# A change to a kernel

A Trainium2 kernel in raw Bass. Each change is traced through the code before it is run; then its result is given, and at the end why.

## The inputs

From the reference program:

~~~python
D_MODEL = 1024
BATCH = 1
SEQ = 256
DEPTH = 2
HEAD_DIM = 64
D_RNN = D_MODEL // 2
H_RNN = D_RNN // HEAD_DIM
RNN_BLOCK = D_RNN // H_RNN
CONV_W = 4
RG_C = 8.0
H_FOX = (D_MODEL // 2) // HEAD_DIM
FOX_W = H_FOX * HEAD_DIM
H_SB = D_MODEL // HEAD_DIM
SB_W = H_SB * HEAD_DIM
D_FF = 11 * D_MODEL // 4
Q_BLOCK = 128
RMS_EPS = 1e-6
N_EVEN = (DEPTH + 1) // 2
N_ODD = DEPTH // 2
HY_IN = 2 * D_RNN + 3 * FOX_W + H_FOX
HY_MIX = D_RNN + FOX_W
GRID_W = 64
CTX_LEN = 256
A_HEADS = 8
A_KV_HEADS = 2
A_WINDOW = 128
A_BLOCK = 128
B_HEADS = 8
NA_ROWS = 8
NA_COLS = 16
QA_W = A_HEADS * HEAD_DIM
KVA_W = A_KV_HEADS * HEAD_DIM
QKVB_W = B_HEADS * HEAD_DIM
EVEN_SPLITS = (QA_W, QA_W + KVA_W, QA_W + 2 * KVA_W, QA_W + 2 * KVA_W + QKVB_W, QA_W + 2 * KVA_W + 2 * QKVB_W)
EVEN_IN = QA_W + 2 * KVA_W + 3 * QKVB_W
EVEN_OUT = (A_HEADS + B_HEADS) * HEAD_DIM
C_HEADS = 16
C_Q_RANK = 384
C_KV_RANK = 256
C_NOPE = 64
C_ROPE = 32
C_V = 64
C_IN = C_Q_RANK + C_KV_RANK + C_ROPE
def setup_inputs(seed=0):
    out = dict(first_inputs(seed))
    for name, value in second_inputs(seed + 1).items():
        if name != "x":
            out[name + "_2"] = value
    return out
def setup_inputs(seed=0):
    import zlib
    import numpy as np
    out = dict(_drawn_inputs(seed))
    spreads = {}
    factors = {'rg_conv_b': 2.921,
     'rg_gate_b': 8.0,
     'fox_qk_norm': 4.707,
     'norm_mix_2': 8.0,
     'a_q_norm_2': 8.0,
     'a_k_norm_2': 8.0,
     'a_sink_2': 8.0,
     'b_q_norm_2': 8.0,
     'b_k_norm_2': 8.0,
     'b_rpb_2': 8.0,
     'o_qa_norm_2': 8.0,
     'o_kva_norm_2': 7.807,
     'o_qn_nope_2': 8.0,
     'o_qn_rope_2': 8.0,
     'o_kn_nope_2': 8.0,
     'o_kn_rope_2': 8.0}
    for name, (base, spread) in spreads.items():
        noise = np.random.default_rng([zlib.crc32(name.encode()), seed]).standard_normal(out[name].shape)
        drawn = base * np.exp(spread * noise) if base else spread * noise
        out[name] = jnp.asarray(drawn.astype(out[name].dtype))
    for name, factor in factors.items():
        out[name] = (out[name] * factor).astype(out[name].dtype)
    return out
~~~

## The kernel

This version passes the check below. Parts that the changes do not touch are left out, as marked.

~~~python
from contextlib import ExitStack
import numpy as np
import concourse.bass as bass
from concourse import mybir
ALU = mybir.AluOpType
ACT = mybir.ActivationFunctionType
F32 = mybir.dt.float32
F32R = mybir.dt.float32r
AX_X = mybir.AxisListType.X
P = 128
D = 1024
DC = D // P
T = 256
TJ = 2 * T
HD = 64
# ... lines 16 to 20 left out
EPS = 1e-6
NEG = -1e30
SLOT = 16 * P
MQ, MR = 96, 32
# ... lines 25 to 40 left out
SEL_W = 78
LSEL_W = SEL_W + 92 + 3 * 64
# ... lines 43 to 50 left out
def build(nc, ap):
    with ExitStack() as ctx:
        def sb(name, shape, dt=F32):
            return ctx.enter_context(nc.sbuf_tensor(name, shape, dt))
        def sem(name):
            return ctx.enter_context(nc.semaphore(name))
        x = sb("x_res", [P, DC, TJ])
        h_both = sb("h_both", [P, 2, DC, TJ], F32R)
        hh, hl = h_both[:, 0, :, :], h_both[:, 1, :, :]
        raw = [sb(f"raw{i}", [P, SLOT]) for i in range(2)]
        wh = [sb(f"w_hi{i}", [P, SLOT], F32R) for i in range(2)]
        wl = [sb(f"w_lo{i}", [P, SLOT], F32R) for i in range(2)]
# ... lines 63 to 69 stand in the diff
        ada_part = sb("ada_part", [P, 64])
        ARENA = 4 * 16384
        at = int(nc.sbuf_usable_end) // 64 * 64 - ARENA - 64
# ... lines 73 to 78 stand in the diff
        n_acc, n_root, n_inv, n_add = (n_blk[:, k * T:(k + 1) * T] for k in range(2, 6))
        ffn_gl, ffn_ul = n_sq[:, 0, :], n_sq[:, 1, :]
        st_small = sb("step_small", [P, 64])
        e_tmp = sb("rope_tmp", [P, T])
        creg = nc.alloc_sbuf_tensor_at("const_region", [P, 2800], F32, offset=creg_at)
        creg_r = nc.alloc_sbuf_tensor_at("const_region_r", [P, 2800], F32R, offset=creg_at)
        mod_part = sb("mod_part", [P, 4])
        raw_a = nc.alloc_sbuf_tensor_at("raw_ada", [P, SLOT], F32, offset=raw_at)
        ya_hi = nc.alloc_sbuf_tensor_at("y_high", [P, 4, TJ], F32R, offset=raw_at)
# ... lines 88 to 94 stand in the diff
            def __init__(self, tile):
                self.tile, self.n = tile, 0
# ... lines 97 to 136 left out
        e_qk, a_v, b_v = ca(13, TJ), ca(4, P), ca(4, 512)
        b_bias = ca(2, 8, T)
# ... lines 139 to 144 stand in the diff
        st_p, st_pt = cst(4, TJ), cst(4, TJ)
        h_sq = scr[:, 0:2 * TJ].rearrange("p (a b) -> p a b", a=2)
        e_sq = n_blk[:, 0:2 * TJ].rearrange("p (a b) -> p a b", a=2)
        e_row = n_blk[:, 2 * TJ:3 * TJ]
        cc = Carve(creg)
        e_sel, e_bsel, cos_a, sin_a, rot_a = cc(SEL_W), cc(13, P), cc(T), cc(T), cc(P)
        NCE = cc.n
        e_bsel_cols = slice(SEL_W, SEL_W + 13 * P)
        e_bsel_r = creg_r[:, e_bsel_cols].rearrange("p (a b) -> p a b", a=13)
        e_row_r = n_blk_r[:, 2 * TJ:3 * TJ]
        e_at = lambda k: k if k < 5 else k - 5
        e_sel_of = lambda k: e_sel[:, 14 - 2 * e_at(k):78 - 2 * e_at(k)]
        cm = Carve(arena)
        l_qn, l_qr, l_kn, l_kr, l_v = cm(8, T), cm(4, T), cm(8, TJ), cm(TJ), cm(4, 1024)
        NL = 3 * T + 2 * TJ
# ... lines 160 to 178 stand in the diff
        b_t = scr[:, 3072:4096].rearrange("p (a b) -> p a b", a=4)
        NORMS = [dict(layer=0, which=0, name="norm_mix", cols=slice(T, TJ), slot=0, adds=7, r_bank=6,
                      items=[(c, 1) for c in range(DC)],
                      sq=[scr[:, 1792 + T * n:1792 + T * n + T] for n in range(2)], acc=scr[:, 2304:2304 + T]),
                 dict(layer=0, which=0, name="norm_mix", cols=slice(0, T), slot=0, adds=7, r_bank=6,
                      items=[(c, 0) for c in range(DC)], sq=[n_sq[:, n, :] for n in range(2)], acc=n_acc),
# ... lines 185 to 202 left out
        lat_loaded = [sem(f"lat_loaded{i}") for i in range(4)]
        ctx_loaded = sem("ctx_loaded")
# ... lines 205 to 210 stand in the diff
        n_turned = sem("n_turned")
        scaled_a = sem("scaled_a")
        g_hi_done = sem("g_hi_done")
        phase_loaded = [sem(f"phase_loaded{i}") for i in range(4)]
# ... lines 215 to 227 left out
        bank_free = sem("bank_free")
# ... lines 229 to 247 left out
        e_rooted, e_row_done, sel_made = sem("e_rooted"), sem("e_row_done"), sem("sel_made")
        e_bias_ready, e_roped = sem("e_bias_ready"), sem("e_roped")
# ... lines 250 to 358 left out
        def hybrid_dve_order():
            steps = list(hybrid_order())
            at = steps.index(("proj", 4))
# ... lines 362 to 380 left out
        N_EVEN_STEPS = 24
        E_STEPS = even_steps()
        def even_order():
            def unit(n):
                yield "a", n
                yield "b", n
# ... lines 387 to 394 left out
            yield "spread", 4
            yield "spread", 0
            yield from unit(8)
            yield "rope", 4
# ... lines 399 to 404 stand in the diff
            for n in range(9, 15):
                for half in "ab":
# ... lines 407 to 409 left out
                    yield from smalls.get((n, half), ())
                    yield "slot", k
# ... lines 412 to 420 stand in the diff
            yield "b", 17
            yield "spread", 6
            yield "spread", 10
            later = {14: 7, 15: 11, 17: 8, 18: 12}
            q = 0
            for k in range(14, N_EVEN_STEPS + 3):
                yield "slot", k
                if k in later:
                    yield "spread", later[k]
                if k in (15, 16, 18, 19, 21, 22, 23, 24):
                    yield "out", q
# ... lines 432 to 437 stand in the diff
        def latent_order():
# ... lines 439 to 491 left out
        LAT_ROOT = {"v": 3, "q": 4, "k": 5}
# ... lines 493 to 503 left out
        def _(sp):
            sp.dma_start(vecs[:], ap["vecs"]).then_inc(vecs_loaded, 16)
            p, off = 0, 0
            for name, n, width in weight_plan():
                panels = ap["weights"][off:off + n * P * width].rearrange("(n p w) -> n p w", p=P, w=width)
                def load(j, s, base=p, panels=panels, width=width):
                    wait(sp, lo_ready, 2 * (base + j - 1))
# ... lines 511 to 513 left out
                for j in range(first):
                    load(j, (p + j) % 2)
                    if j == 0:
# ... lines 517 to 519 left out
                        sp.dma_start(base_c[:], ap["base_c"]).then_inc(base_loaded, 16)
                    else:
                        sp.dma_start(x[:, :, T:TJ], ap["x_ctx"]).then_inc(ctx_loaded, 16)
                pairs = (n - first) // 2
# ... lines 524 to 566 left out
        def _(act):
# ... lines 568 to 575 left out
            def hi_next(rel, i, per_iter, e, w, between=None):
                base = pos.p + rel + 1
# ... lines 578 to 601 left out
            def b_root(n):
                job = NORMS[n]
                act.wait_ge(b_summed, n + 1)
                nc.scalar.activation(small[:, 16:16 + job["tiles"]].unsqueeze(2),
                                     psum[:, job["bank"]:job["bank"] + job["tiles"], 0:1], ACT.Sqrt,
                                     bias=small[:, 40:41]).then_inc(b_rooted, 1)
            def b_hi(n, items):
                job = NORMS[n]
                for i in items:
                    (c, w), g = job["items"][i], job["n_item"] + i
                    col = 48 * job["layer"] + 24 * job["which"] + c
                    act.wait_ge(b_t_made, g + 1)
                    nc.scalar.activation(hh[:, c, who_cols(w)], b_t[:, g % 4, :], ACT.Identity,
                                         bias=mods[:, col, w:w + 1]).then_inc(b_hi_made, 1)
# ... lines 616 to 678 left out
            def tell(s, out, in_, func, **kw):
                nc.scalar.activation(out, in_, func, **kw).then_inc(s, 1)
            def hybrid_slot(k):
# ... lines 682 to 686 left out
                if k < 4:
                    z = 4 * (k % 2)
                    act.wait_ge(hs_shifted, k + 1)
                    for t in range(2):
                        for m in range(2):
                            n = z + 2 * t + m
                            tell(hs_exp, st_p[:, 2 * (k % 2) + m, F_COLS[t]], psum[:, 2 + m, F_COLS[t]], ACT.Exp,
                                 bias=st_small[:, 8 + n:9 + n], accum_out=st_small[:, 16 + n:17 + n])
            def hybrid():
                unit_of = {}
                for what, k in hybrid_act_order():
# ... lines 698 to 720 left out
                    elif what == "gates":
                        for c in range(4):
                            act.wait_ge(h_gate, c + 1)
                            for g, dst in enumerate((ra, ia)):
                                tell(h_tanh, dst[:, c, :], psum[:, 2 + c, g * T:(g + 1) * T], ACT.Tanh,
                                     bias=small[:, 24 + 4 * g + c:25 + 4 * g + c], scale=0.5)
# ... lines 727 to 750 left out
                    elif what == "gelu" and k == 0:
                        act.wait_ge(bank_free, unit_of[9] + 3)
# ... lines 753 to 771 left out
            def stick_pair(k):
                if k < 8:
# ... lines 774 to 776 left out
                    for h in (2 * k, 2 * k + 1):
                        act.wait_ge(sb_e_done, 4 * k + 1 + h % 2)
                        nc.scalar.activation(sb_e[:, h % 2, :], sb_e[:, h % 2, :], ACT.Ln, bias=1.0).then_inc(sb_e_done, 1)
# ... lines 780 to 784 left out
            def step_slot(k, first, end):
                if first < k <= end:
                    act.wait_ge(st_turned, k)
                    wait(act, st_out, k - 2)
                    for m in range(2):
                        nc.scalar.activation(st_pt[:, 2 * ((k - 1) % 2) + m, :], psum[:, 4 + m, :],
                                             ACT.Copy).then_inc(st_turn_in, 1)
# ... lines 792 to 801 left out
            def even():
                sums = 0
                unit_of = {}
                for what, k in even_order():
# ... lines 806 to 820 left out
                    elif what == "sum":
                        if k == 0:
                            act.wait_ge(phase_loaded[2], 32)
                            tell(sel_made, creg_r[0:64, e_bsel_cols], creg[0:64, e_bsel_cols], ACT.Copy)
                        act.wait_ge(bank_free, unit_of[k + (k >= 5)] + 3)
# ... lines 826 to 831 stand in the diff
                                             bias=small[0:64, 40:41]).then_inc(e_rooted, 1)
# ... lines 833 to 838 stand in the diff
                        if k % 4 == 0:
                            hi_next(0, 0, 1, pos.e, SLOT)
# ... lines 841 to 843 left out
                        if k > 8:
                            act.wait_ge(bank_free, pos.u + 2)
# ... lines 846 to 848 left out
                act.wait_ge(bank_free, pos.u + 2)
                b_square(2, 7)
            def latent():
                unit_of = {}
                for what, k in latent_order():
# ... lines 854 to 873 left out
                    elif what == "sum" and k[0] not in ("cq", "kv"):
                        n = LAT_SQ[k]
                        act.wait_ge(bank_free, unit_of[k] + 3)
                        act.wait_ge(e_sq_used, EVEN_SQ + n - 2)
                        sq = e_sq[:, n % 2, :]
                        if k[0] in ("qr", "qn"):
                            sq = sq.rearrange("p (a b) -> p a b", a=2)
                        nc.scalar.activation(sq, lat_home(*k), ACT.Square).then_inc(l_sq_made, 1)
                    elif what == "root":
                        if k == "v":
# ... lines 884 to 899 stand in the diff
                    elif what == "slot":
                        step_slot(k, N_EVEN_STEPS, N_LAT)
                    elif what == "out":
# ... lines 903 to 907 left out
                        if k > 4:
                            act.wait_ge(bank_free, pos.u + 2)
# ... lines 910 to 913 left out
                act.wait_ge(bank_free, pos.u + 2)
# ... lines 915 to 941 left out
            def final_square(i, j):
                c = 2 * i + j
                if c:
                    act.wait_ge(bank_free, pos.u + c + 2)
# ... lines 946 to 955 left out
            act.wait_ge(bank_free, pos.u + 2)
# ... lines 957 to 961 left out
        def _(dve):
# ... lines 963 to 977 left out
            def lo_next(rel, i, per_iter, w=SLOT):
                base = pos.p + rel + 1
                lo(base % 2, base + per_iter * i, w)
            def lo(s, p, w):
                for n, a in enumerate((slice(0, w // 2), slice(w // 2, w))):
                    dve.wait_ge(hi_ready, 2 * p + n + 1)
                    V.tensor_tensor(wl[s][:, a], raw[s][:, a], wh[s][:, a].bitcast(F32),
                                    ALU.subtract).then_inc(lo_ready, 1)
            def lo_half(n):
                base = pos.p + 1
# ... lines 988 to 1013 left out
            def swiglu_evac(f):
                n0, ab = pos.n("unit"), 11 * f
                def low(n, j, c):
# ... lines 1017 to 1168 left out
            def stack_halves(row, row_r, turn):
                step(V.reciprocal(turn, row[0:64, :]))
                step(V.tensor_copy(row_r[0:64, :], turn))
                V.tensor_tensor(row_r[32:64, :], turn[32:64, :], row_r[32:64, :].bitcast(F32),
                                ALU.subtract).then_inc(e_row_done, 1)
# ... lines 1174 to 1460 left out
            def b_low(n, i):
# ... lines 1462 to 1464 left out
                V.scalar_tensor_tensor(hl[:, c, who_cols(w)], b_t[:, g % 4, :],
                                       mod(job["layer"], 3 * job["which"], c, w), hh[:, c, who_cols(w)].bitcast(F32),
                                       ALU.add, ALU.subtract).then_inc(hc_ready if w else hl_ready, 1)
# ... lines 1468 to 1476 left out
            def gated_unit(c, bank, e, u, layer, what, joint):
# ... lines 1478 to 1485 left out
                ins.then_inc(bank_free, 1)
# ... lines 1487 to 1519 left out
            def step_read(k):
                s = E_STEPS[k]
                if s["last"]:
# ... lines 1523 to 1528 left out
                    V.tensor_tensor(y_lo[:, s["c"], cols], o, y_hi[:, s["c"], cols].bitcast(F32),
                                    ALU.subtract).then_inc(st_y, 1)
            def step_slot(k, first, end):
                if k >= first + 3:
# ... lines 1533 to 1539 stand in the diff
                step(V.tensor_scalar(st_small[:, 57:58], vec("b_qn"), HD ** -0.5, None, ALU.mult))
                qa, qb = st_small[:, 56:57], st_small[:, 57:58]
                gains = [qa] * 4 + [vec("a_kn")] + [qb] * 4 + [vec("b_kn")] * 4
                def bias_piece(n):
                    if n == 0:
                        dve.wait_ge(phase_loaded[2], 32)
# ... lines 1546 to 1561 left out
                for what, k in even_order():
# ... lines 1563 to 1575 left out
                    elif what == "root":
                        dve.wait_ge(e_rooted, k + 1)
                        stack_halves(e_row, e_row_r, psum[0:64, 7, :])
                    elif what == "spread":
                        dve.wait_ge(gemm_done, pos.e + 1)
                        V.scalar_tensor_tensor(e_qk[:, k, :], e_qk[:, k, :], gains[k], psum[:, pos.u % 2, :], ALU.mult,
                                               ALU.mult).then_inc(bank_free, 1)
# ... lines 1583 to 1585 left out
                    elif what == "rope":
                        dve.wait_ge(gemm_done, pos.e + 1)
                        V.tensor_tensor(e_tmp[:], psum[:, pos.u % 2, 0:T], sin_a[:], ALU.mult).then_inc(bank_free, 1)
                        freed(pos.u)
                        step(V.tensor_tensor(e_qk[:, k, 0:T], e_qk[:, k, 0:T], cos_a[:], ALU.mult))
                        V.tensor_tensor(e_qk[:, k, 0:T], e_qk[:, k, 0:T], e_tmp[:], ALU.add).then_inc(e_roped, 1)
# ... lines 1592 to 1597 stand in the diff
                        if k % 4 == 0:
                            lo_next(0, 0, 1)
# ... lines 1600 to 1606 left out
            def relu2(bank, e, u, dst, fs, gn, two=False):
                dve.wait_ge(gemm_done, e)
                r, ps = mlp_r[:], psum[:, bank, :]
                if two:
                    r, ps = r.rearrange("p (a b) -> p a b", a=2), psum[:, 2:4, 0:T]
                V.tensor_scalar(r, ps, 0.0, None, ALU.max).then_inc(bank_free, 1)
                freed(u)
                V.tensor_tensor(mlp_g[:], mlp_r[:], mlp_r[:], ALU.mult).then_inc(ffn_seq, 1)
                dve.wait_ge(ffn_seq, fs + 1)
                V.tensor_copy(flat(gh, dst, 512), mlp_g[:]).then_inc(ffn_seq, 1)
                dve.wait_ge(ffn_seq, fs + 2)
                V.tensor_tensor(flat(gl, dst, 512), mlp_g[:], flat(gh, dst, 512).bitcast(F32),
                                ALU.subtract).then_inc(g_ready, 1)
                dve.wait_ge(g_ready, gn)
# ... lines 1621 to 1632 stand in the diff
                if not final:
                    cond_rows()
# ... lines 1635 to 1648 left out
            def mlp_latent():
                fb, gb = pos.n("fseq"), pos.n("g")
# ... lines 1651 to 1657 left out
                def evac_out(i, j):
                    if j % 2:
# ... lines 1660 to 1667 left out
                        V.scalar_tensor_tensor(xs, psum[:, bank, 0:T], g, xs, ALU.mult, ALU.add).then_inc(bank_free, 1)
                        freed(pos.u + k)
                stage(4, 4, 1, 2, evac_out, last=True)
            def latent():
# ... lines 1672 to 1675 left out
                dve.wait_ge(phase_loaded[3], 16)
                def taken(ins):
                    ins.then_inc(bank_free, 1)
# ... lines 1679 to 1681 left out
                for what, k in latent_order():
# ... lines 1683 to 1701 left out
                    elif what == "side" or what == "v" and k == 0:
                        dve.wait_ge(v_made, k + 1)
                        V.tensor_scalar(l_v[:, k, 0:TJ], psum[:, V_SIDE[k], :], small[:, 24 + 2 * k:25 + 2 * k], None,
                                        ALU.mult).then_inc(v_scaled, 1)
                    elif what == "v" and k > 3:
                        t, half = k % 4, k // 4
                        dve.wait_ge(gemm_done, pos.e + 1)
                        taken(V.tensor_scalar(l_v[:, t, half * TJ:(half + 1) * TJ], psum[:, bank, :],
# ... lines 1710 to 1722 stand in the diff
                            ps = ps.rearrange("p (a b) -> p a b", a=2)
                        dve.wait_ge(gemm_done, pos.e + 1)
                        taken(V.scalar_tensor_tensor(v, v, gains[k[0]], ps, ALU.mult, ALU.mult))
                    elif what == "rope":
                        if k[0] == "kr":
# ... lines 1728 to 1735 left out
                        V.tensor_tensor(v, v, t, ALU.add).then_inc(e_roped, 1)
                        dve.wait_ge(e_roped, 5 + pos.n("l_ropes", 1))
# ... lines 1738 to 1767 left out
        def _(pe):
# ... lines 1769 to 1781 left out
            def panel(rel, i, per_iter):
                base = pos.p + rel
                pe.wait_ge(lo_ready, 2 * (base + per_iter * i + 1))
                return base % 2
            def bank(u):
                pe.wait_ge(bank_free, u + 1)
# ... lines 1788 to 1843 left out
            def ffn(f):
# ... lines 1845 to 1856 left out
                gb = pos.n("g", 22) - 22
# ... lines 1858 to 1918 left out
            def unit():
                bank(pos.u)
                b = pos.u % 2
                pos.u += 1
                pos.e += 1
                return psum[:, b, :]
# ... lines 1925 to 2098 left out
            def stick():
                u0 = pos.u
                for what, k in stick_order():
                    if what == "proj":
                        s = take()
                        if k[1] < 2:
                            (two_chunks if k != (0, 0) else first_chunks)(unit(), s).then_inc(gemm_done, 1)
# ... lines 2106 to 2109 left out
                        if k == (0, 2):
                            pe.wait_ge(phase_loaded[1], 16)
# ... lines 2112 to 2142 left out
            def step_scores(k):
                s = E_STEPS[k]
                c, L, base = s["c"], s["L"], s["base"]
                wait(pe, st_exp, sum(len(v["jobs"]) for v in E_STEPS[0:k]))
                if s["kind"] == "l":
                    t = s["jobs"][0][1]
                    for m in range(2):
                        r = slice(64 * m, 64 * m + 64)
# ... lines 2151 to 2153 left out
                        ins = mm(psum[:, 2 + m, :], l_qr[r:r + 32, c // 2, t * P:(t + 1) * P], l_kr[r:r + 32, :],
                                 start=False, stop=True, tile_position=(r, 0))
# ... lines 2156 to 2171 stand in the diff
                wait(pe, st_turn_in, 2 * k)
                if k in (0, N_EVEN_STEPS):
# ... lines 2174 to 2187 left out
                tiles = range(4) if s["base"] == 0 else range(2, 4)
# ... lines 2189 to 2205 left out
            def even():
                rope_after = {}
                for what, k in even_order():
# ... lines 2209 to 2249 left out
                    elif what == "sum":
                        if k == 0:
                            pe.wait_ge(phase_loaded[2], 32)
                        if k == 5:
                            pe.wait_ge(e_row_done, 1)
# ... lines 2255 to 2258 left out
                    elif what == "spread":
                        pe.wait_ge(sel_made, 1)
# ... lines 2261 to 2264 left out
                        pe.wait_ge(e_row_done, 1 + (k >= 5))
                        mm(out, e_bsel_r[0:64, k, :], e_row_r[0:64, :], start=True, stop=True).then_inc(gemm_done, 1)
                    elif what == "rope":
                        pe.wait_ge(bank_free, rope_after[k])
# ... lines 2269 to 2281 stand in the diff
                    elif what == "out":
                        if k % 4 == 0:
# ... lines 2284 to 2286 left out
                        y_hi, y_lo = (ya_hi, ya_lo) if k < 8 else (hh, hl)
# ... lines 2288 to 2333 left out
            def latent():
                pe.wait_ge(phase_loaded[3], 16)
# ... lines 2336 to 2338 left out
                for what, k in latent_order():
# ... lines 2340 to 2369 left out
                    elif what in ("qr", "qn"):
                        if (what, k) == ("qr", 0):
                            pe.wait_ge(bank_free, pos.u + 2)
# ... lines 2373 to 2381 left out
                    elif what == "v":
                        t, half = k % 4, k // 4
                        if k in V_SIDE:
                            if k == 2:
                                pe.wait_ge(e_rooted, LAT_ROOT["q"])
                            if k == 3:
                                pe.wait_ge(e_rooted, LAT_ROOT["k"])
                        else:
                            unit_of_v[k] = pos.u
                        out, made = (psum[:, V_SIDE[k], :], v_made) if k in V_SIDE else (unit(), gemm_done)
                        tile = slice(t * P, (t + 1) * P)
                        cols = [slice(kk * D + half * TJ, kk * D + half * TJ + TJ) for kk in range(2)]
                        product(out, [(kv_of(lat_hi, kk)[:, tile], kv_of(lat_lo, kk)[:, tile], wh[s][:, cols[kk]],
                                       wl[s][:, cols[kk]]) for kk in range(2)]).then_inc(made, 1)
                    elif what == "sum" and k == ("kv", 0):
# ... lines 2397 to 2403 stand in the diff
                                         start=c == 0, stop=c == 1)
                                if t == 3:
                                    ins.then_inc(e_sq_used, 1)
                    elif what == "sum":
                        n = LAT_SQ[k]
                        name, c = k
# ... lines 2410 to 2422 stand in the diff
                        name, c = k
                        if name in ("qr", "qn"):
# ... lines 2425 to 2441 stand in the diff
                        out = unit()
                        if k[0] == "kr":
# ... lines 2444 to 2447 left out
                    elif what == "slot":
                        n = k - N_EVEN_STEPS
                        if n < 16 and n % 2 == 0:
                            c = n // 2
                            pe.wait_ge(bank_free, max(spread_of["k", c], spread_of["qn", c // 2]) + 3)
                            pe.wait_ge(e_roped, 5 + 2 + c // 4)
# ... lines 2454 to 2456 left out
                        if n == 10:
                            pe.wait_ge(bank_free, unit_of_v[7] + 3)
# ... lines 2459 to 2507 left out
def _weights(i):
# ... lines 2509 to 2511 left out
        ins = []
# ... lines 2513 to 2538 left out
    for half in range(2):
# ... lines 2540 to 2542 left out
    kr = np.tile(o[:, 640:672], (1, 4))
# ... lines 2544 to 2558 left out
    flat, at = np.empty(total, np.float32), 0
# ... lines 2560 to 2592 left out
def _rope(rows, half):
    t = np.arange(T)
    inv = (np.float32(10000.0) ** (-np.arange(half, dtype=np.float32) / np.float32(half))).astype(np.float32)
    cos, sin, rot = np.zeros((rows, T), np.float32), np.zeros((rows, T), np.float32), np.zeros((rows, rows), np.float32)
# ... lines 2597 to 2600 left out
        cos[r], sin[r] = np.cos(angle), np.sin(angle)
# ... lines 2602 to 2606 left out
def _join(*parts):
    out = []
    for a in parts:
        a = np.asarray(a, np.float32).reshape(a.shape[0], -1)
        out.append(np.pad(a, ((0, P - a.shape[0]), (0, 0))))
    return np.ascontiguousarray(np.concatenate(out, axis=1))
def _head_tables(chunks, width):
    sel, bsel = np.zeros((P, chunks, width), np.float32), np.zeros((width, chunks, P), np.float32)
    for c in range(chunks):
        for half in range(2):
# ... lines 2617 to 2619 left out
def _arrays(i):
# ... lines 2621 to 2634 left out
    sel, bsel = _head_tables(8, 16)
# ... lines 2636 to 2651 left out
    for first, n in ((0, 5), (5, 8)):
        bsel[:, first:first + n] = _head_tables(n, 32)[1]
    sel = np.zeros((P, SEL_W), np.float32)
    for half in range(2):
        sel[64 * half:64 * half + 64, [14 + half, 46 + half]] = 1.0 / HD
    even_sel = sel
    cos, sin, rot = _rope(P, 16)
# ... lines 2659 to 2662 left out
    out["even_m"] = _join(by_tile(np.abs(q - k) <= 128), np.tile(np.where(ok, 0.0, NEG), (2, 4)))
    pad = np.pad(i["b_rpb_2"][0], ((0, 0), (0, 0), (GRID - NA_COLS, GRID - NA_COLS)))
    r, c = (a.reshape(2, P).T[:, :, None] for a in (np.arange(T) // GRID, np.arange(T) % GRID))
# ... lines 2666 to 2686 stand in the diff
    from concourse.bass_utils import run_bass_kernel_spmd
    arrays = _arrays({k: np.asarray(v) for k, v in inputs.items()})
    nc = bacc.Bacc("TRN2", target_bir_lowering=False, num_devices=1)
    ap = {name: nc.dram_tensor(f"in_{name}", a.shape, mybir.dt.from_np(a.dtype), kind="ExternalInput").ap()
          for name, a in arrays.items()}
    ap["out"] = nc.dram_tensor("out_x", (P, DC, T), F32, kind="ExternalOutput").ap()
# ... lines 2693 to 2696 left out
~~~

## The check

Each version is built for the chip and then run in the instruction-level simulator with its race detector on. The run must end, and the outputs must be finite and agree with the reference within bounds. A version can fail by a data race, a semaphore race, a deadlock, NaN or inf, wrong values, a read of memory that it has not written, or a refusal by the build. The simulator fills memory that was never written with NaN and refuses most reads of bytes that still belong to an earlier tile.

## Change 1, to the kernel above

~~~diff
--- before.py
+++ after.py
@@ -63,7 +63,6 @@
         scr = sb("scratch", [P, 4096])
         small = sb("small", [P, 64])
         vecs = sb("vecs", [P, NV])
-        base_c = sb("base_c", [P, 2 * P + 2])
         mods = sb("mods", [P, 96, 2])
         gmod = sb("gmod", [P, 6, DC])
         cond_s = sb("cond_silu", [P, DC, 32])
@@ -73,6 +72,9 @@
         raw_at = at - 4 * SLOT
         creg_at = raw_at - 4 * 2800
         blk_at = creg_at - 4 * 6 * T
+        base_at = (blk_at - 4 * (2 * P + 2)) // 64 * 64
+        base_c = nc.alloc_sbuf_tensor_at("base_c", [P, 2 * P + 2], F32, offset=base_at)
+        ident_r = nc.alloc_sbuf_tensor_at("ident_r", [P, P], F32R, offset=base_at)
         n_blk = nc.alloc_sbuf_tensor_at("norm_blk", [P, 6 * T], F32, offset=blk_at)
         n_blk_r = nc.alloc_sbuf_tensor_at("norm_blk_r", [P, 6 * T], F32R, offset=blk_at)
         n_sq = n_blk[:, 0:TJ].rearrange("p (a b) -> p a b", a=2)
@@ -88,7 +90,7 @@
         g_both = nc.alloc_sbuf_tensor_at("g_both", [P, 2, 8192], F32R, offset=at)
         gh, gl = g_both[:, 0, :], g_both[:, 1, :]
         arena = nc.alloc_sbuf_tensor_at("arena", [P, 16384], F32, offset=at)
-        assert int(nc.sbuf_base) <= blk_at
+        assert int(nc.sbuf_base) <= base_at
         psum = ctx.enter_context(nc.psum_tensor("psum", [P, 8, 512], F32))
         ident, mean_w, ada_sel = base_c[:, 0:P], base_c[:, P:2 * P], base_c[:, 2 * P:2 * P + 2]
         class Carve:
@@ -139,6 +141,8 @@
         ac0 = ca.n
         w_mask, col_mask = ca(2, T), ca(T)
         ac1 = ca.n
+        e_qk_lo = nc.alloc_sbuf_tensor_at("e_qk_low", [P, 13, TJ], F32R, offset=at)
+        w_mask_r = nc.alloc_sbuf_tensor_at("w_mask_r", [P, 2, T], F32R, offset=at + 4 * ac0)
         ya_lo = nc.alloc_sbuf_tensor_at("y_low", [P, 4, TJ], F32R, offset=at + 4 * ca.n)
         assert ca.n + 4 * TJ <= 16384
         cst = Carve(scr)
@@ -160,19 +164,12 @@
         lat_hi = nc.alloc_sbuf_tensor_at("lat_high", [P, NL], F32R, offset=at + 4 * cm.n)
         lat_lo = nc.alloc_sbuf_tensor_at("lat_low", [P, NL], F32R, offset=at + 4 * (cm.n + NL))
         cm.n += 2 * NL
-        l_row_r = nc.alloc_sbuf_tensor_at("l_row_r", [P, T], F32R, offset=at + 4 * cm.n)
         l_row, l_tmp = cm(T), cm(TJ)
         assert cm.n <= 16384
         cd = Carve(creg)
-        l_sel, l_bn, l_br, l_bk = cd(LSEL_W), cd(8, P), cd(4, P), cd(P)
+        l_sel, l_bn, l_br, l_bk = cd(15, 32), cd(8, P), cd(4, P), cd(P)
         cos_m, sin_m, rot_m, l_mean, l_eps = cd(T), cd(T), cd(P), cd(2), cd(2)
         NCM = cd.n
-        l_bsel_cols = slice(LSEL_W, LSEL_W + 13 * P)
-        l_bsel_r = creg_r[:, l_bsel_cols].rearrange("p (a b) -> p a b", a=13)
-        l_sel_n = lambda c: l_sel[:, 14 - 2 * c:78 - 2 * c]
-        l_sel_r = lambda c: l_sel[:, SEL_W + 12 - 4 * c:SEL_W + 76 - 4 * c]
-        l_sel_at = lambda n: l_sel[:, SEL_W + 92 + 64 * n:SEL_W + 156 + 64 * n]
-        l_bn_r, l_br_r, l_bk_r = l_bsel_r[:, 0:8, :], l_bsel_r[:, 8:12, :], l_bsel_r[:, 12, :]
         cq_of = lambda t, c: t[:, c * T:(c + 1) * T]
         kv_of = lambda t, c: t[:, 3 * T + c * TJ:3 * T + (c + 1) * TJ]
         b_diag = scr[:, 2560:3072].rearrange("p (a b) -> p a b", a=4)
@@ -205,6 +202,7 @@
         x_new = sem("x_new")
         n_sq_made = sem("n_sq_made")
         n_acc_done = sem("n_acc_done")
+        e_hi_made, e_lo_made, mask_made = sem("e_hi_made"), sem("e_lo_made"), sem("mask_made")
         n_summed = sem("n_summed")
         n_rooted = sem("n_rooted")
         n_inv_done = sem("n_inv_done")
@@ -399,6 +397,8 @@
             yield "sum", 6
             yield "rope", 0
             yield "spread", 1
+            yield "low", 4
+            yield "low", 0
             smalls = {(9, "b"): (("rope", 1), ("spread", 2)), (10, "b"): (("spread", 3), ("rope", 2)),
                       (11, "b"): (("rope", 3),)}
             k = 0
@@ -412,9 +412,11 @@
                     k += 1
             yield "root", 1
             yield from unit(15)
-            yield from unit(16)
             yield "spread", 5
             yield "spread", 9
+            yield from unit(16)
+            yield "low", 5
+            yield "low", 9
             yield "slot", 12
             yield "a", 17
             yield "slot", 13
@@ -432,6 +434,19 @@
                     q += 1
             for q in range(8, 16):
                 yield "out", q
+        E_LOW_IN = {1: (1,), 4: (2,), 6: (3,), 14: (6, 10), 15: (7,), 16: (11,), 18: (8,), 19: (12,)}
+        E_HI = [k for what, k in even_order() if what == "spread" and k > 4 or what == "rope"]
+        E_LOW = [k for what, k in even_order() if what == "low" and k < 5]
+        E_LOW += [k for n in (1, 4, 6) for k in E_LOW_IN[n]] + [5, 9]
+        E_LOW += [k for n in (14, 15, 16, 18, 19) for k in E_LOW_IN[n]]
+        def e_high(k):
+            if k < 4:
+                return ya_hi[:, k, :]
+            if k == 4:
+                return ya_lo[:, 3, :]
+            if k in (5, 9):
+                return n_blk_r[:, TJ * (k == 9):TJ * (k == 9) + TJ]
+            return hh[:, k - 1, :] if k < 9 else hl[:, k - 5, :]
         LAT_SIDE = {("cq", 2): 2, ("kv", 0): 4}
         V_AHEAD = 5
         V_SIDE = {0: 4, 1: 5, 2: 6, 3: 7}
@@ -826,6 +841,10 @@
                         wait(act, e_sq_used, sums - 1)
                         nc.scalar.activation(e_sq[:, sums % 2, :], e_qk[:, k, :], ACT.Square).then_inc(e_sq_made, 1)
                         sums += 1
+                        if k == 0:
+                            act.wait_ge(phase_loaded[2], 32)
+                            tell(mask_made, w_mask_r[:], w_mask, ACT.Copy)
+                            tell(mask_made, ident_r[:], ident, ACT.Copy)
                     elif what == "root":
                         act.wait_ge(e_sq_used, (5, 13)[k])
                         nc.scalar.activation(e_row[0:64, :], psum[0:64, 7, :], ACT.Sqrt,
@@ -833,6 +852,12 @@
                     elif what in ("spread", "rope"):
                         pos.u += 1
                         pos.e += 1
+                        if what == "rope" or k > 4:
+                            if what == "rope":
+                                act.wait_ge(e_roped, (k + 1) % 5 + 1)
+                            else:
+                                act.wait_ge(bank_free, pos.u + 2)
+                            tell(e_hi_made, e_high(k), e_qk[:, k, :], ACT.Copy)
                     elif what == "slot":
                         step_slot(k, 0, N_EVEN_STEPS)
                     elif what == "out":
@@ -884,16 +909,14 @@
                             act.wait_ge(e_sq_used, EVEN_SQ + LAT_SQ["kv", 1])
                             nc.scalar.activation(small[:, 24:32], psum[:, 5, 0:8], ACT.Sqrt,
                                                  bias=small[:, 40:41]).then_inc(e_rooted, 1)
-                            act.wait_ge(phase_loaded[3], 16)
-                            tell(sel_made, creg_r[0:64, l_bsel_cols], creg[0:64, l_bsel_cols], ACT.Copy)
                         elif k == "k":
                             act.wait_ge(e_sq_used, EVEN_SQ + LAT_SQ["k", 7])
-                            nc.scalar.activation(e_row[0:64, :], psum[0:64, 7, :], ACT.Sqrt,
-                                                 bias=l_eps[0:64, 1:2]).then_inc(e_rooted, 1)
+                            nc.scalar.activation(e_row[0:17, :], psum[0:17, 7, :], ACT.Sqrt,
+                                                 bias=l_eps[0:17, 1:2]).then_inc(e_rooted, 1)
                         else:
                             act.wait_ge(e_sq_used, EVEN_SQ + LAT_SQ["qn", 3])
-                            nc.scalar.activation(l_row[0:64, :], psum[0:64, 6, 0:T], ACT.Sqrt,
-                                                 bias=l_eps[0:64, 0:1]).then_inc(e_rooted, 1)
+                            nc.scalar.activation(l_row[0:32, :], psum[0:32, 6, 0:T], ACT.Sqrt,
+                                                 bias=l_eps[0:32, 0:1]).then_inc(e_rooted, 1)
                     elif what in ("spread", "rope"):
                         pos.u += 1
                         pos.e += 1
@@ -1533,7 +1556,13 @@
                     step_read(k - 3)
                 if k < end:
                     step_shift(k)
+                    if not first:
+                        for key in E_LOW_IN.get(k, ()):
+                            even_low(key)
                     step_weigh(k)
+            def even_low(k):
+                dve.wait_ge(e_hi_made, E_HI.index(k) + 1)
+                V.tensor_tensor(e_qk_lo[:, k, :], e_qk[:, k, :], e_high(k).bitcast(F32), ALU.subtract).then_inc(e_lo_made, 1)
             def even():
                 step(V.tensor_scalar(st_small[:, 48:56], vecs[:, VOFF["sink"]:VOFF["sink"] + 8], -1.0, None, ALU.mult))
                 step(V.tensor_scalar(st_small[:, 56:57], vec("a_qn"), HD ** -0.5, None, ALU.mult))
@@ -1592,6 +1621,8 @@
                         dve.wait_ge(e_roped, (k + 1) % 5 + 1)
                         pos.u += 1
                         pos.e += 1
+                    elif what == "low":
+                        even_low(k)
                     elif what == "slot":
                         step_slot(k, 0, N_EVEN_STEPS)
                     elif what == "out":
@@ -1621,12 +1652,12 @@
             def mlp_joint(final):
                 fb, gb = pos.n("fseq"), pos.n("g")
                 def evac(i, j):
+                    for m in range(2):
+                        k = 4 * i + 2 * j + m
+                        relu2((pos.u + m) % 2, pos.e + k + 1, pos.u + k, k * 512, fb + 2 * k, gb + k + 1)
                     if final:
                         k = 2 * i + j
                         mod_panel(ADA_PANELS + 8 + k, 32 + 2 * k, False)
-                    for m in range(2):
-                        k = 4 * i + 2 * j + m
-                        relu2((pos.u + m) % 2, pos.e + k + 1, pos.u + k, k * 512, fb + 2 * k, gb + k + 1)
                 stage(4, 2, 2, 4, evac, peel=int(not final), split=not final)
                 pos.n("fseq", 32)
                 pos.n("g", 16)
@@ -1710,13 +1741,9 @@
                                               small[:, 24 + 2 * t:25 + 2 * t], None, ALU.mult))
                     elif what == "root":
                         dve.wait_ge(e_rooted, LAT_ROOT[k])
-                        if k == "v":
-                            V.reciprocal(small[:, 24:32], small[:, 24:32]).then_inc(e_row_done, 1)
-                            dve.wait_ge(e_row_done, LAT_ROOT[k])
-                        elif k == "q":
-                            stack_halves(l_row, l_row_r, psum[0:64, 2, 0:T])
-                        else:
-                            stack_halves(e_row, e_row_r, psum[0:64, 2, :])
+                        r = {"v": small[:, 24:32], "k": e_row[0:17, :], "q": l_row[0:32, :]}[k]
+                        V.reciprocal(r, r).then_inc(e_row_done, 1)
+                        dve.wait_ge(e_row_done, LAT_ROOT[k])
                     elif what == "spread":
                         v, ps = lat_home(*k), psum[:, bank, :]
                         if k[0] in ("qr", "qn"):
@@ -2156,16 +2183,20 @@
                     ins.then_inc(st_scored, 1)
                     return
                 q, key = (c, 4) if s["kind"] == "a" else (5 + c, 9 + c)
+                pairs = ((e_high(q), e_high(key)), (e_high(q), e_qk_lo[:, key, :]), (e_qk_lo[:, q, :], e_high(key)))
                 for t in sorted({job[1] for job in s["jobs"]}):
-                    for m in range(2):
-                        r = slice(64 * m, 64 * m + 64)
-                        col = 0 if base == 0 else t * T
-                        ins = mm(psum[:, 2 + m, col:col + L], e_qk[r, q, base + t * P:base + (t + 1) * P],
-                                 e_qk[r, key, TJ - L:TJ], start=True, stop=base != 0)
+                    col = 0 if base == 0 else t * T
+                    for n, (qs, ks) in enumerate(pairs):
+                        for m in range(2):
+                            r = slice(64 * m, 64 * m + 64)
+                            ins = mm(psum[:, 2 + m, col:col + L], qs[r, base + t * P:base + (t + 1) * P], ks[r, TJ - L:TJ],
+                                     start=n == 0, stop=base != 0 and n == 2)
                 if base == 0:
                     for m, t, col in s["jobs"]:
-                        bias = w_mask[:, t, :] if s["kind"] == "a" else b_bias[:, t, 2 * c + m, :]
-                        ins = mm(psum[:, 2 + m, 0:T], ident, bias, start=False, stop=True)
+                        if s["kind"] == "a":
+                            ins = mm(psum[:, 2 + m, 0:T], ident_r[:], w_mask_r[:, t, :], start=False, stop=True)
+                        else:
+                            ins = mm(psum[:, 2 + m, 0:T], ident, b_bias[:, t, 2 * c + m, :], start=False, stop=True)
                 ins.then_inc(st_scored, 1)
             def step_turn(k):
                 s = E_STEPS[k]
@@ -2269,13 +2300,14 @@
                         out = unit()
                         mm(out[:, 0:T], rot_a[:], e_qk[:, k, 0:T], start=True, stop=True).then_inc(gemm_done, 1)
                     elif what == "slot":
-                        if k in (0, 3, 6, 9):
-                            pe.wait_ge(e_roped, k // 3 + 2)
+                        if k == 0:
+                            pe.wait_ge(mask_made, 2)
                         if k == 12:
                             pe.wait_ge(e_bias_ready, 8)
-                        if k in (12, 15, 18, 21):
-                            c = (k - 12) // 3
-                            pe.wait_ge(bank_free, max(rope_after[5 + c], rope_after[9 + c]))
+                        if k % 3 == 0 and k < N_EVEN_STEPS:
+                            c = k // 3
+                            needs = (c, 4) if c < 4 else (1 + c, 5 + c)
+                            pe.wait_ge(e_lo_made, 1 + max(E_LOW.index(n) for n in needs))
                         if k == 14:
                             pe.wait_ge(bank_free, pos.u + 2)
                         step_slot(k, 0, N_EVEN_STEPS)
@@ -2397,7 +2429,7 @@
                         pe.wait_ge(l_sq_made, LAT_SQ["kv", 1])
                         n = LAT_SQ["kv", 0]
                         for c in range(2):
-                            mm(psum[0:64, 7, :], l_sel_at(1), e_sq[:, (n + c) % 2, :], start=c == 0, stop=False)
+                            mm(psum[0:17, 7, :], l_sel[:, 14, 0:17], e_sq[:, (n + c) % 2, :], start=c == 0, stop=False)
                         for t in range(4):
                             for c in range(2):
                                 ins = mm(psum[:, 5, 2 * t:2 * t + 2], e_sq[:, (n + c) % 2, t * P:(t + 1) * P], l_mean,
@@ -2410,13 +2442,13 @@
                         pe.wait_ge(l_sq_made, n)
                         sq = e_sq[:, n % 2, :]
                         if name == "cq":
-                            ins = mm(psum[0:64, 6, 0:T], l_sel_at(0), sq[:, 0:T], start=c == 0, stop=False)
+                            ins = mm(psum[0:32, 6, 0:T], l_sel[:, 13, :], sq[:, 0:T], start=c == 0, stop=False)
                         elif name in ("qr", "qn"):
                             for m in range(2):
-                                ins = mm(psum[0:64, 6, 0:T], (l_sel_r if name == "qr" else l_sel_n)(2 * c + m),
+                                ins = mm(psum[0:32, 6, 0:T], l_sel[:, 2 * c + m + (8 if name == "qr" else 0), :],
                                          sq[:, m * T:(m + 1) * T], start=False, stop=k == ("qn", 3) and m == 1)
                         else:
-                            ins = mm(psum[0:64, 7, :], l_sel_at(2) if name == "kr" else l_sel_n(c), sq, start=False,
+                            ins = mm(psum[0:17, 7, :], l_sel[:, 12 if name == "kr" else c, 0:17], sq, start=False,
                                      stop=k == ("k", 7))
                         ins.then_inc(e_sq_used, 1)
                     elif what == "spread":
@@ -2425,17 +2457,16 @@
                             pe.wait_ge(e_row_done, LAT_ROOT["q"])
                         else:
                             pe.wait_ge(e_row_done, LAT_ROOT["k"])
-                        pe.wait_ge(sel_made, 2)
                         spread_of[k] = pos.u
                         out = unit()
                         if name in ("qr", "qn"):
-                            table = l_br_r if name == "qr" else l_bn_r
+                            table = l_br if name == "qr" else l_bn
                             for m in range(2):
-                                ins = mm(out[:, m * T:(m + 1) * T], table[0:64, 2 * c + m, :], l_row_r[0:64, :], start=True,
+                                ins = mm(out[:, m * T:(m + 1) * T], table[0:32, 2 * c + m, :], l_row[0:32, :], start=True,
                                          stop=True)
                         else:
-                            table = l_bk_r if name == "kr" else l_bn_r[:, c, :]
-                            ins = mm(out, table[0:64, :], e_row_r[0:64, :], start=True, stop=True)
+                            table = l_bk if name == "kr" else l_bn[:, c, :]
+                            ins = mm(out, table[0:17, :], e_row[0:17, :], start=True, stop=True)
                         ins.then_inc(gemm_done, 1)
                     elif what == "rope":
                         pe.wait_ge(bank_free, spread_of[k] + 3)
@@ -2666,21 +2697,21 @@
     kr, kc = np.arange(T) // GRID, np.arange(T) % GRID
     rel = pad[:, kr - r + 7, kc - c + GRID - 1]
     out["rpb"] = np.ascontiguousarray(rel.transpose(1, 2, 0, 3).reshape(P, -1))
-    bn, br, bk = (np.zeros(n, np.float32) for n in ((32, 8, P), (32, 4, P), (32, P)))
-    sel_r, sel_q, sel_v, sel_kr = (np.zeros((P, n), np.float32) for n in (92, 64, 64, 64))
+    sel, bn, br, bk = (np.zeros(n, np.float32) for n in ((P, 15, 32), (32, 8, P), (32, 4, P), (32, P)))
     for c in range(8):
         for half in range(2):
+            sel[64 * half:64 * half + 64, c, 2 * c + half] = 1.0 / HD
             bn[2 * c + half, c, 64 * half:64 * half + 64] = 1.0
     for c in range(4):
         for j in range(4):
-            sel_r[MR * j:MR * j + MR, [28 + j, 60 + j]] = 1.0 / MR
+            sel[MR * j:MR * j + MR, 8 + c, 16 + 4 * c + j] = 1.0 / MR
             br[16 + 4 * c + j, c, MR * j:MR * j + MR] = 1.0
-    bk[16], sel_kr[0:MR, [16, 48]] = 1.0, 1.0 / MR
-    sel_q[:], sel_v[:, 0:16], sel_v[:, 32:48] = EPS / 384, EPS / 256, EPS / 256
+    sel[0:MR, 12, 16], bk[16] = 1.0 / MR, 1.0
+    sel[:, 13, :], sel[:, 14, 0:16] = EPS / 384, EPS / 256
     eps = np.full((P, 2), EPS * EPS, np.float32)
-    eps[[16, 48], 1] = EPS
+    eps[16, 1] = EPS
     cos, sin, rot = _rope(P, 8)
-    out["latent_c"] = _join(even_sel, sel_r, sel_q, sel_v, sel_kr, *(np.concatenate([a, a]) for a in (bn, br, bk)), cos, sin, rot, np.full((P, 2), 1.0 / 256), eps)
+    out["latent_c"] = _join(sel, bn, br, bk, cos, sin, rot, np.full((P, 2), 1.0 / 256), eps)
     return out
 def kernel(**inputs):
     import concourse.bacc as bacc
~~~

### Trace

1. Hunks in order.
- `base_c` moves to a fixed offset `base_at`; `ident_r` (F32R, [P, P]) aliases its first 128 columns; the assert tightens to `base_at`.
- `e_qk_lo` (F32R, [P, 13, TJ]) sits at `offset=at`; `w_mask_r` aliases `w_mask`.
- Latent tables go back to plain F32: `l_sel` is `cd(15, 32)`; `l_row_r` and `l_bsel_r` are removed.
- New semaphores `e_hi_made`, `e_lo_made`, `mask_made`.
- `even_order` gains "low" 4, 0, 5, 9; spreads 5 and 9 move ahead of `unit(16)`.
- `E_LOW_IN`, `E_HI`, `E_LOW`, and `e_high`, which puts high parts in `ya_hi`, `ya_lo[:, 3]`, `n_blk_r`, `hh`, `hl`.
- ScalarE: in-place F32R copies of mask and identity, high copies of `e_qk`, latent roots on 17 and 32 partitions.
- VectorE: `even_low`, a reorder in `mlp_joint`, latent reciprocals in place.
- TensorE: three-term scores in banks 2 and 3, new slot waits, latent sums and spreads on 17 and 32 rows.
- Host tables for `latent_c`.

2. Space. `base_c` is 258 x 4 = 1032 bytes; it leaves the bump region and lands below `blk_at`, adding at most 63 bytes of rounding. The total cannot be formed from the printed lines.

3. Where does `e_qk_lo` live? `arena` is allocated at `offset=at`, and `e_qk, a_v, b_v = ca(13, TJ), ...` is the first printed carve, with `self.n` starting at 0. The line that creates `ca` is left out. The change's own `offset=at + 4 * ac0` for `w_mask_r` shows that `ca` counts from `at`. The count is 6656 + 512 + 2048 + 4096 = 13312 = `ac0`, then 768 of masks gives 14080, and 2048 of `ya_lo` gives 16128, within 16384. Only 256 elements are spare, so `e_qk_lo` is in practice the bytes of `e_qk`. `even_low` therefore replaces chunk k by its low part in place: `V.tensor_tensor(e_qk_lo[:, k, :], e_qk[:, k, :], e_high(k).bitcast(F32), ALU.subtract)`.

4. Does anything read `e_qk[:, k]` after its low write? The scores now read only `e_high` and `e_qk_lo`. The rope matmul reads `e_qk[:, k, 0:T]` before VectorE's rope add, which waits on `gemm_done`; the high copy waits on `e_roped`; the low waits on `e_hi_made`. The Square of chunk k precedes the root, which precedes the spread. That chain orders every older reader ahead of the overwrite.

5. Semaphore counts. `E_HI` = 4, 0, 1, 2, 3, 5, 9, 6, 10, 7, 11, 8, 12. Rope 4 waits `e_roped` at (4+1)%5+1 = 1, rope 0 at 2, rope 3 at 5, matching the rope order. `E_LOW` = 4, 0, 1, 2, 3, 5, 9, 6, 10, 7, 11, 8, 12, the order in which VectorE issues them. Slot 0 needs (0, 4), waiting at 2; slot 3 at 3; slot 9 at 5; slot 12 needs (5, 9), at 7; slot 15 needs (6, 10), at 9; slot 18 at 11; slot 21 at 13. These replace the removed `e_roped` and `bank_free` waits, which they imply.

6. Deadlock? With two halves for each n in 9..14, slots 0..11 follow them: rope 1 at (9, b) precedes slot 1, rope 2 at (10, b) precedes slot 3, rope 3 at (11, b) precedes slot 5. Lows of 1, 2, 3 run in slots 1, 4, 6, each after its high copy in ScalarE's order. Spreads 6 and 10 precede slot 14; spread 7 follows slot 14 and its low is in slot 15; 11 follows slot 15, low in 16; 8 follows 17, low in 18; 12 follows 18, low in 19. Each low precedes the TensorE slot that needs it (15, 18, 21), so no cycle forms. The spread wait `pos.u + 2` after the increment equals the unit index plus 3, the form of `unit_of[k] + 3`.

7. High parts 5 and 9 in `n_blk_r[:, 0:1024]`, which is `e_sq`. Root 1 waits `e_sq_used` at 13, so all sum matmuls have read it before spread 5. `e_row` is columns 1024..1535, disjoint. Reads end at slot 14 (c = 0 of kind b).

8. High parts in `hh[:, 5..7]` (k = 6, 7, 8) and `hl[:, 5..7]` (k = 10, 11, 12). The projection units read `hh`, `hl`; spread 6 is yielded after `"b", 17`, its matmul completes after them in TensorE order, and the copy waits for VectorE's spread. That closes the projection reads. The "out" steps with k >= 8 use `(hh, hl)` as y; kind b has c = 0..3, and if `step_read` writes `y[:, s["c"]]` it touches chunks 0..3 only. Those lines are left out.

9. High parts in `ya_hi[:, 0..3]` and `ya_lo[:, 3]`. `step_read` writes y chunk c; the column mapping and its waits (lines 1523 to 1528) are left out. Chunk c is read by slots 3c..3c+2, and `step_read(k - 3)` runs in slot k. A last step at 3c+2 writes after the scores are done. A last step at 3c would write in slot 3c+3, after VectorE's `step_shift(3c+2)`, which consumes the scores of step 3c+2. So `ya_hi[:, c]` is free by then. Key chunk 4 in `ya_lo[:, 3]` is read until slot 11; y chunk 3 is written from slot 13 on, after `step_shift(11)`. `ya_hi` also aliases `raw_a`, the ada staging buffer; the first write under `ya_hi` moves from slot 3 or later to rope 0. The waits that free `raw_a` are left out.

10. Accumulation flags. For `base != 0`, two t groups share a bank: t = 0 runs n = 0, 1, 2 to its stop before t = 1 starts, so the second `start` clears bits of a finished group only. For `base == 0`, n = 0 starts columns 0..L, n = 1, 2 add, and the bias matmul adds on 0..T with `stop=True`. Rows m = 0 and m = 1 go to different banks, so these two row tiles do not write one bank at the same time, which the Trainium skill's page on PSUM leaves to software to prevent.

11. F32R producers. `e_high` is written by ScalarE under F32R names, `e_qk_lo` by VectorE, `w_mask_r` and `ident_r` by ScalarE copies, with TensorE waiting `mask_made` at 2 in slot 0. The copy onto `ident_r` rewrites bytes that TensorE may have read as `ident` earlier. It follows `act.wait_ge(bank_free, ...)` for a later unit, whose matmuls complete after those reads. Does TensorE read `ident` between that unit and slot 0? The printed lines of the unit, sum, spread and rope steps do not; the v units and some lines of the sum and spread steps are left out. `phase_loaded[2]` at 32 covers the mask load. Whether a matmul may read F32 `ident` over F32R-written bytes, the Trainium skill does not say.

12. Latent tables. Width: 480 + 1024 + 512 + 128 + 512 + 128 + 4 = 2788, within 2800. Bank 7 rows 0..16 are started by `l_sel[:, 14, 0:17]`, k chunks add rows 2c+half, kr adds row 16 with `eps[16, 1] = EPS`. Bank 6 rows 0..31 are started by `l_sel[:, 13, :]`. Contractions of 17 and 32 rows read only rows the roots wrote. The removed `sel_made` wait guarded tables now covered by `pe.wait_ge(phase_loaded[3], 16)`; ScalarE's read of `l_eps` follows `e_sq_used` increments from TensorE past that wait. `e_row_done` still gains one per root.

13. `mlp_joint` swaps two VectorE blocks; `mod_panel` is left out, and `relu2` keeps its own waits.

14. Weighing. No printed line shows a certain fault. The riskiest new accesses are the in-place low write over `e_qk`, closed by `dve.wait_ge(e_hi_made, E_HI.index(k) + 1)`, and the reuse of `ya_hi` and `ya_lo[:, 3]`, closed by `step_shift` order. What remains possible is a race on the aliased `ident_r` or `raw_a`, or a refusal of an F32R operand. The forecast is a pass, with moderate confidence.

Verdict before the run: it passes the check (chance of passing: 57 in 100).

### Result

The version read memory that it had not written, or went out of bounds.

~~~text
RuntimeError: Attempt to read data for sbuf tensor base_c_49 (id: 21) accessed memory that's potentially conflicting with
  - ident_r_50 (line 77, 
~~~

## Trying a fix

The message, cut after "line 77", refuses a read through `base_c` (id 21) of bytes that now belong to `ident_r`; line 77 is the allocation of `ident_r` at `offset=base_at`. Its 128 columns are exactly `ident = base_c[:, 0:P]`. At sum 0 ScalarE's `tell(mask_made, ident_r[:], ident, ACT.Copy)` hands them to `ident_r`, yet `ident` stays in use: certainly by the b_bias matmul from slot 12 on, and likely earlier in left-out turns. Which read raised the message is not shown. The repair must leave `base_c` the owner of its bytes. The arena has room: 14080 + 2048 = 16128 of 16384, so 128 columns fit behind `ya_lo`. Renaming readers would not reach the left-out ones. `w_mask_r` has no printed later read through `w_mask`, and `e_qk_lo` none through `e_qk`.

~~~diff
--- before.py
+++ after.py
@@ -75,5 +75,4 @@
         base_at = (blk_at - 4 * (2 * P + 2)) // 64 * 64
         base_c = nc.alloc_sbuf_tensor_at("base_c", [P, 2 * P + 2], F32, offset=base_at)
-        ident_r = nc.alloc_sbuf_tensor_at("ident_r", [P, P], F32R, offset=base_at)
         n_blk = nc.alloc_sbuf_tensor_at("norm_blk", [P, 6 * T], F32, offset=blk_at)
         n_blk_r = nc.alloc_sbuf_tensor_at("norm_blk_r", [P, 6 * T], F32R, offset=blk_at)
@@ -145,5 +144,6 @@
         w_mask_r = nc.alloc_sbuf_tensor_at("w_mask_r", [P, 2, T], F32R, offset=at + 4 * ac0)
         ya_lo = nc.alloc_sbuf_tensor_at("y_low", [P, 4, TJ], F32R, offset=at + 4 * ca.n)
-        assert ca.n + 4 * TJ <= 16384
+        ident_r = nc.alloc_sbuf_tensor_at("ident_r", [P, P], F32R, offset=at + 4 * (ca.n + 4 * TJ))
+        assert ca.n + 4 * TJ + P <= 16384
         cst = Carve(scr)
         st_p, st_pt = cst(4, TJ), cst(4, TJ)
~~~

Every read of `ident` finds bytes last written through `base_c`, and only the a-kind mask matmul reads `ident_r`. The new place ends at column 16256. It lies under `g_both`, whose earlier matmul reads precede the unit that ScalarE awaits, and whose later writes follow the score matmuls. A left-out user of the last 256 columns, or a hidden race on `raw_a`, remains possible. A pass is more likely than not. Chance of passing: 77 in 100.

The patched version passed the check.

The pass confirms that `ident` and `ident_r` work from separate bytes; no chip ran the patched version. It cures the fault with no wait added and keeps the three-term scores. It gives up 128 of the 256 spare arena columns. The forecast's ordering of `g_both`'s earlier matmul reads is a guess at left-out lines, though the race detector raised nothing there. The printed code shows no other place to mend.

## Why change 1 failed

The rule that decides the case is the check's own: it refuses most reads under one tensor name of bytes last written under another, whatever values they hold. Before the change `base_c` had no alias, so each read through `ident` found bytes written under its own name. On a chip (not run) the aliased bytes would likely still hold an identity matrix, since the copy writes it onto itself. The patch therefore mends which name owns the bytes; nothing printed shows that a chip would have computed a wrong value without it.

The trace in hindsight. Step 11 reached the place and left it open. It treated the alias as a question of ordering and dtype, checked only reads "between that unit and slot 0", and never asked under which name the bytes were last written when `ident` is read after the copy. The diff prints both halves: the copy into `ident_r[:]` and, in the `else` branch of `step_scores`, a matmul that still takes `ident`. Step 14's "No printed line shows a certain fault" is false, and it ranked `ident_r` as a possible race. The test that was needed is the one of step 4, applied to names: `e_qk_lo` and `w_mask_r` alias too, but every printed reader that follows the write under the new name uses the new name. The patched version keeps both of those aliases, and `ya_hi` over `raw_a`. The semaphore and space counts in steps 3, 5 and 12 hold.

To carry over. When a change adds a second tensor name at the offset of an existing one and writes through it, list every read under the old name that comes before those bytes are written under the old name again. The simulator refused such a read here even though the write was a copy of the same values.
